# A change to a kernel

A Trainium2 kernel in Tile for eight cores. Each change is traced through the code before it is run; then its result is given, and at the end why.

## The inputs

From the reference program:

~~~python
D_MODEL = 1024
BATCH = 1
SEQ = 512
DEPTH = 2
N_MIXERS = 2
ATTN_PAIRS = ((128, 1), (512, 4), (2048, 16))
N_ATTN_GROUPS = len(ATTN_PAIRS)
HEADS_PER_GROUP = 8
HEAD_DIM = D_MODEL // HEADS_PER_GROUP
ATTN_WIDTH = HEADS_PER_GROUP * HEAD_DIM
QKV_WIDTH = N_ATTN_GROUPS * 3 * ATTN_WIDTH
N_ALIBI_HEADS = N_ATTN_GROUPS * HEADS_PER_GROUP
Q_BLOCK = 128
POOL_WINDOWS = (2, 4, 8, 16)
POOL_GROUPS = len(POOL_WINDOWS)
POOL_GROUP_DIM = D_MODEL // POOL_GROUPS
D_FF = ((8 * D_MODEL + 3 * 256 - 1) // (3 * 256)) * 256
N_ATTN_LAYERS = (DEPTH + 1) // 2
N_POOL_LAYERS = DEPTH // 2
RMS_EPS = 1e-6
kernel_name = "dilated_attn_pool_hybrid_trunk"
_drawn_inputs = setup_float32
def setup_float32(seed: int = 0) -> dict:
    key = jax.random.key(0)
    ks = jax.random.split(key, 13)
    f32 = jnp.float32
    nA, nP = N_ATTN_LAYERS, N_POOL_LAYERS
    return {
        "x": jax.random.normal(ks[0], (BATCH, SEQ, D_MODEL), f32),
        "attn_norm": 1.0 + 0.02 * jax.random.normal(ks[1], (nA, D_MODEL), f32),
        "w_qkv": jax.random.normal(ks[2], (nA, D_MODEL, QKV_WIDTH), f32) * D_MODEL ** -0.5,
        "w_attn_out": jax.random.normal(ks[3], (nA, ATTN_WIDTH, D_MODEL), f32) * ATTN_WIDTH ** -0.5,
        "pool_norm": 1.0 + 0.02 * jax.random.normal(ks[4], (nP, D_MODEL), f32),
        "w_pool_in": jax.random.normal(ks[5], (nP, D_MODEL, D_MODEL), f32) * D_MODEL ** -0.5,
        "w_pool_group": jax.random.normal(ks[6], (nP, POOL_GROUPS, POOL_GROUP_DIM, POOL_GROUP_DIM), f32) * POOL_GROUP_DIM ** -0.5,
        "pool_scale": 0.5 + 0.1 * jax.random.normal(ks[7], (nP, D_MODEL), f32),
        "ffn_norm": 1.0 + 0.02 * jax.random.normal(ks[8], (DEPTH, D_MODEL), f32),
        "w_ffn_gate_up": jax.random.normal(ks[9], (DEPTH, D_MODEL, 2 * D_FF), f32) * D_MODEL ** -0.5,
        "w_ffn_down": jax.random.normal(ks[10], (DEPTH, D_FF, D_MODEL), f32) * D_FF ** -0.5,
        "final_norm": 1.0 + 0.02 * jax.random.normal(ks[11], (D_MODEL,), f32),
    }
def setup_float32(seed=0):
    import zlib
    import numpy as np
    out = dict(_drawn_inputs(seed))
    spreads = {}
    factors = {'attn_norm': 4.712, 'pool_norm': 7.691, 'ffn_norm': 2.917, 'final_norm': 2.83}
    for name, (base, spread) in spreads.items():
        noise = np.random.default_rng([zlib.crc32(name.encode()), seed]).standard_normal(out[name].shape)
        drawn = base * np.exp(spread * noise) if base else spread * noise
        out[name] = __import__('jax').numpy.asarray(drawn.astype(out[name].dtype))
    for name, factor in factors.items():
        out[name] = (out[name] * factor).astype(out[name].dtype)
    return out
def setup_inputs():
    return {k: jnp.asarray(v).astype(jnp.bfloat16) for k, v in setup_float32(0).items()}
~~~

## The kernel

This version passes the check below.

~~~python
import numpy as np
import ml_dtypes
import concourse.bass as bass
import concourse.tile as tile
from concourse import mybir
BF = mybir.dt.bfloat16
F32 = mybir.dt.float32
F32R = mybir.dt.float32r
ALU = mybir.AluOpType
ACTF = mybir.ActivationFunctionType
AX = mybir.AxisListType
GROUP = [list(range(8))]
CORES = ("core_a", "core_b", "hbm")
EPS = 1e-6
ENG = mybir.EngineType
NEG = -1.0e30
def input_shard_spec():
    return {
        "w_attn_out": (None, None, CORES),
        "w_ffn_down": (None, None, CORES),
        "ffn_norm": (None, CORES),
        "pool_norm": (None, CORES),
        "pool_scale": (None, CORES),
    }
def _token_order():
    s = np.arange(128)
    return 4 * (s % 32) + s // 32
def _tables():
    bf = ml_dtypes.bfloat16
    tok = _token_order()
    c_bf = np.eye(128, dtype=np.float32).astype(bf)
    slopes = np.exp2(-8.0 * np.arange(1, 25, dtype=np.float32) / 24).reshape(3, 8)
    sl = np.zeros((8, 128, 3), np.float32)
    for h in range(8):
        sl[h, :, :] = slopes[:, h][None, :]
    q = tok
    dist = np.full((128, 2, 4, 128), NEG, np.float32)
    for v in range(2):
        d = 128 + q[:, None] - q[None, :]
        dist[:, v, 1] = np.where(d <= 128, -d, NEG)
        d = q[:, None] - q[None, :]
        dist[:, v, 2] = np.where(d >= 0, -d, NEG)
        for slot, n in ((0, 2 + v), (3, v)):
            i = 32 * n + q // 4
            j = np.arange(64)
            dd = i[:, None] - j[None, :]
            dist[:, v, slot, 0:64] = np.where(dd >= 0, -4.0 * dd, NEG)
            same = (i[:, None] - j[None, :]) % 4 == 0
            dist[:, v, slot, 64:128] = np.where((dd >= 0) & same, -4.0 * dd, NEG)
    dist = dist.reshape(128, 1024).astype(bf)
    band = np.zeros((8, 128, 3, 128), np.float32)
    for core in range(8):
        w = (2, 4, 8, 16)[core // 2]
        for kind in range(3):
            off = 128 if kind == 2 else 0
            lag = off + q[None, :] - q[:, None]
            cnt = np.minimum(q + 1, w) if kind == 0 else np.full(128, w)
            mat = ((lag >= 0) & (lag < w)) / cnt[None, :].astype(np.float32)
            mat = mat - (lag == 0)
            band[core, :, kind, :] = mat
    band = band.astype(bf)
    return c_bf, sl, dist, band
def kernel(tc, ins, outs):
    from contextlib import ExitStack
    nc = tc.nc
    pid = nc.partition_id()
    c_bf_np, sl_np, dist_np, band_np = _tables()
    t_bf = nc.inline_tensor(c_bf_np, name="t_bf")
    t_sl = nc.inline_tensor(sl_np, name="t_sl")
    t_dist = nc.inline_tensor(dist_np, name="t_dist")
    t_band = nc.inline_tensor(band_np, name="t_band")
    x_d = ins["x"][0]
    out_d = outs[0][0]
    wq_d = ins["w_qkv"][0].rearrange("(k p) (b c) -> p k b c", p=128, b=9)
    wo_d = ins["w_attn_out"][0].rearrange("(k p) c -> p k c", p=128)
    wpi_d = ins["w_pool_in"][0].rearrange("(k p) c -> p k c", p=128)
    wpg_d = ins["w_pool_group"][0].rearrange("g (k p) c -> p g k c", p=128)
    wgu_d = [ins["w_ffn_gate_up"][l].rearrange("(k p) (u c) -> p k u c", p=128, u=2) for l in range(2)]
    wd_d = [ins["w_ffn_down"][l].rearrange("(r i) c -> i r c", r=8) for l in range(2)]
    J_ROWS = (128, 128, 96)
    with ExitStack() as ctx:
        sb = ctx.enter_context(tc.sbuf_pool(name="sb", bufs=1))
        wk = ctx.enter_context(tc.sbuf_pool(name="wk", bufs=2))
        ps = ctx.enter_context(tc.psum_pool(name="ps", bufs=1))
        def bank(shape, dtype=F32, name="mm"):
            return ps.tile(shape, dtype, name=name, tag="mm", bufs=8)
        ident_b = sb.tile([128, 128], BF, name="ident_b")
        ident_f = sb.tile([128, 128], F32, name="ident_f")
        ones_r = sb.tile([128, 128], F32R, name="ones_r")
        ones_b = sb.tile([128, 256], BF, name="ones_b")
        slp = sb.tile([128, 3], F32, name="slp")
        dist = sb.tile([128, 2, 4, 128], BF, name="dist", tag="XD")
        bias = sb.tile([128, 2, 4, 128], F32, name="bias")
        band = sb.tile([128, 3, 128], BF, name="band")
        g_rows = sb.tile([8, 128], BF, name="g_rows")
        g_attn_f = sb.tile([128, 8], F32, name="g_attn_f")
        gv_b = sb.tile([128, 4], BF, name="gv_b")
        gv = sb.tile([128, 5], F32, name="gv")
        gfin = sb.tile([128, 128], BF, name="gfin")
        expo = sb.tile([128, 8], F32, name="expo")
        x_nat = [sb.tile([128, 1024], BF, name=f"x_nat{n}", tag=f"X{n}" if n else "weffx") for n in range(4)]
        x_own = sb.tile([128, 4, 128], BF, name="x_own")
        wf = {
            b: sb.tile([128, 8, 128], F32R, name=f"wf{b}", tag=f"W{2 * (b // 3) + b % 3}") for b in (0, 1, 3, 4, 6, 7)
        }
        wv = [sb.tile([128, 8, 128], BF, name=f"wv{g}") for g in range(3)]
        wo = sb.tile([128, 8, 128], BF, name="wo")
        wgu = [[[sb.tile([128, 4, 352], BF, name=f"wgu{l}{u}{a}", tag=f"W{2 * u + a}" if l else f"G{2 * u + a}") for a in range(2)] for u in range(2)] for l in range(2)]
        wd = [[sb.tile([128, 8, 128], BF, name=f"wd{l}{j}", tag=(f"W{4 + j}" if j < 2 else "D3") if l else f"D{j}") for j in range(3)] for l in range(2)]
        wpi = [sb.tile([128, 4, 256], BF, name=f"wpi{a}", tag="XD" if a else "X1") for a in range(2)]
        wpg = sb.tile([128, 2, 128], BF, name="wpg")
        xT = [sb.tile([128, 8, 256], BF, name=f"xT{h}") for h in range(2)]
        xTf = [sb.tile([128, 8, 256], F32R, name=f"xTf{h}") for h in range(2)]
        o_own = [sb.tile([128, 256], BF, name=f"o_own{h}") for h in range(2)]
        o_all = [sb.tile([128, 8, 256], BF, name=f"o_all{h}") for h in range(2)]
        res = [sb.tile([128, 512], F32, name=f"res{s}") for s in range(3)]
        resg = [sb.tile([128, 512], F32, name=f"resg{s}", tag="resg") for s in range(2)]
        xg = [[sb.tile([128, 256], BF, name=f"xg{s}{h}") for h in range(2)] for s in range(3)]
        xa = [[sb.tile([128, 8, 256], BF, name=f"xa{s}{h}") for h in range(2)] for s in range(2)]
        xa.append(xa[0])
        ssc = [[sb.tile([128, 2], F32, name=f"ssc{s}{h}") for h in range(2)] for s in range(3)]
        ssa = [[sb.tile([128, 8, 2], F32, name=f"ssa{s}{h}") for h in range(2)] for s in range(3)]
        hT = [[[sb.tile([128, 256], BF, name=f"hT{l}{h}{j}", tag=f"hT{h}{j}") for j in range(3)] for h in range(2)] for l in range(2)]
        hA = [[[sb.tile([128, 8, 256], BF, name=f"hA{h}{j}") for j in range(3)] for h in range(2)]]
        hA.append(hA[0])
        fin = [sb.tile([128, 72], F32, name=f"fin{n}") for n in range(4)]
        fina = [sb.tile([128, 8, 72], F32, name=f"fina{n}") for n in range(4)]
        shared = [t[:] for t in o_all]
        for h in range(2):
            shared += [xa[s][h][:] for s in range(2)] + [ssa[s][h][:] for s in range(3)]
            shared += [hA[0][h][j][:] for j in range(3)]
        shared += [t[:] for t in fina]
        n_sems = 2 + 6 + 6 + 12 + 4
        cc = ctx.enter_context(tc.collective(replica_groups=GROUP, shared_outs=shared, sems=n_sems))
        ctx.enter_context(tc.manual_schedule(engines={ENG.PE, ENG.Activation, ENG.DVE, ENG.Pool, ENG.SP}))
        sem_it = iter(cc.sems)
        def gather(dst, src):
            sem = next(sem_it)
            inc = cc.remote_dma_broadcast_einops(dst, src, remote_sem=sem, repeat="R p f -> S p R f")
            cc.wait_inc(sem, inc, acquire=[dst])
        st = {}
        def load_x(n):
            nc.sync.dma_start(
                out=x_nat[n][:], in_=x_d[128 * n : 128 * n + 128, :].rearrange("(i c) d -> c i d", c=4)
            )
        def load_wq(b):
            src = wq_d[:, :, b, bass.ds(pid * 128, 128)]
            if b % 3 == 2:
                nc.sync.dma_start(out=wv[b // 3][:], in_=src)
            else:
                st[b] = wk.tile([128, 8, 128], BF, name="wst", tag="y", bufs=4)
                nc.sync.dma_start(out=st[b][:], in_=src)
        def conv(b):
            nc.gpsimd.tensor_copy(wf[b][:], st[b][:])
        def load_ffn(l):
            for u in range(2):
                for a in range(2):
                    nc.sync.dma_start(
                        out=wgu[l][u][a][:],
                        in_=wgu_d[l][:, 4 * a : 4 * a + 4, u, bass.ds(pid * 352, 352)],
                    )
            for j in range(3):
                rows = J_ROWS[j]
                nc.sync.dma_start(out=wd[l][j][0:rows], in_=wd_d[l][128 * j : 128 * j + rows])
        load_x(0)
        nc.scalar.dma_start(out=ident_b[:], in_=t_bf[:, :])
        nc.scalar.dma_start(out=g_rows[:], in_=ins["attn_norm"][0].rearrange("(k p) -> k p", p=128))
        load_x(1)
        load_wq(0)
        load_x(2)
        load_wq(1)
        load_x(3)
        load_wq(3)
        load_wq(4)
        nc.vector.memset(ones_b[:], 1.0)
        nc.vector.tensor_copy(ones_r[:], ones_b[:, 0:128])
        nc.gpsimd.memset(expo[:], -0.5)
        nc.scalar.preload_act_table(ACTF.Exp)
        def warm(n):
            w = bank([128, 256])
            for _ in range(n):
                nc.tensor.matmul(w[:], lhsT=ones_b[:, 0:128], rhs=ones_b[:], start=True, stop=True)
        def rstd_cols(dst, sumsq, cols):
            t = wk.tile([128, 8], F32, name="rs_t")
            nc.vector.tensor_scalar(t[:, 0:cols], sumsq, 1.0 / 1024, EPS, ALU.mult, ALU.add)
            nc.gpsimd.tensor_tensor(dst, t[:, 0:cols], expo[:, 0:cols], ALU.pow)
        def rows_diag(rcol):
            dg = wk.tile([128, 2, 128], F32R, name="dg")
            for n in range(2):
                nc.vector.tensor_scalar(dg[:, n], ident_f[:], rcol[:, n : n + 1], None, ALU.mult)
            return dg
        def rows_mm(dst, dg):
            pr = bank([128, 256])
            nc.tensor.matmul(pr[:], lhsT=ones_r[:], rhs=dg[:].rearrange("p n t -> p (n t)"), start=True, stop=True)
            nc.scalar.copy(dst, pr[:])
        ss0 = sb.tile([128, 4], F32, name="ss0")
        r0 = sb.tile([128, 4], F32, name="r0")
        rb0 = [sb.tile([128, 256], F32, name=f"rb0{h}") for h in range(2)]
        def x_square(n):
            junk = wk.tile([128, 1024], BF, name="junk", tag="y", bufs=4)
            nc.scalar.activation(junk[:], x_nat[n][:], ACTF.Square, accum_out=ss0[:, n : n + 1])
        def x_transpose(n):
            h, lo = n // 2, 128 * (n % 2)
            pt = bank([128, 8, 128], BF)
            for k in range(8):
                nc.tensor.transpose(pt[:, k, :], x_nat[n][:, 128 * k : 128 * k + 128], ident_b[:])
            nc.vector.tensor_tensor(
                xTf[h][:, :, lo : lo + 128], pt[:],
                g_attn_f[:].unsqueeze(2).to_broadcast([128, 8, 128]), ALU.mult,
            )
        def x_rstd(h):
            rstd_cols(r0[:, 2 * h : 2 * h + 2], ss0[:, 2 * h : 2 * h + 2], 2)
        def x_norm(h, lo, hi, eng):
            eng.tensor_tensor(
                xT[h][:, lo:hi, :], xTf[h][:, lo:hi, :].bitcast(F32),
                rb0[h][:].unsqueeze(1).to_broadcast([128, hi - lo, 256]), ALU.mult,
            )
        qT = [[sb.tile([128, 256], F32R if g == 0 else F32, name=f"qT{g}{h}") for h in range(2)] for g in range(3)]
        kT = [[sb.tile([128, 256], F32R if g == 0 else F32, name=f"kT{g}{h}") for h in range(2)] for g in range(3)]
        v0 = [sb.tile([128, 2, 128], BF, name=f"v0{h}") for h in range(2)]
        v12 = [sb.tile([128, 4, 128], BF, name=f"v12{h}") for h in range(2)]
        def qk_mm(g, j, h):
            acc = bank([128, 256])
            w = wf[3 * g + j]
            for k in range(8):
                nc.tensor.matmul(acc[:], lhsT=w[:, k, :], rhs=xTf[h][:, k, :], start=(k == 0), stop=(k == 7))
            return acc
        def qk_evac(g, j, h, acc):
            if j == 0:
                nc.vector.scalar_tensor_tensor(qT[g][h][:], acc[:], 128.0 ** -0.5, rb0[h][:], ALU.mult, ALU.mult)
            else:
                nc.vector.tensor_tensor(kT[g][h][:], acc[:], rb0[h][:], ALU.mult)
        def qk(g, h):
            for j in range(2):
                qk_evac(g, j, h, qk_mm(g, j, h))
        def v_first(h):
            acc = bank([128, 2, 128])
            for n in range(2):
                for k in range(8):
                    nc.tensor.matmul(
                        acc[:, n, :], lhsT=xT[h][:, k, 128 * n : 128 * n + 128], rhs=wv[0][:, k, :],
                        start=(k == 0), stop=(k == 7),
                    )
            nc.scalar.copy(v0[h][:], acc[:])
        def v_rest(h, eng_copy):
            acc = bank([128, 4, 128])
            for c in range(4):
                for k in range(8):
                    for g in (1, 2):
                        for n in range(2):
                            at = 64 * (g - 1) + 32 * n
                            nc.tensor.matmul(
                                acc[at : at + 32, c, :], lhsT=xT[h][:, k, 128 * n + 32 * c : 128 * n + 32 * c + 32],
                                rhs=wv[g][:, k, :], start=(k == 0), stop=(k == 7), tile_position=(0, at),
                            )
            eng_copy(v12[h][:], acc[:])
        def s_mm(n):
            h, lo = n // 2, 128 * (n % 2)
            first = {0: 2, 1: 1, 2: 0, 3: 0}[n]
            s = bank([128, 4, 128])
            q0 = qT[0][h][:, lo : lo + 128]
            if first <= 1:
                m = n - 1
                nc.tensor.matmul(
                    s[:, 1, :], lhsT=q0, rhs=kT[0][m // 2][:, 128 * (m % 2) : 128 * (m % 2) + 128], start=True, stop=True
                )
            nc.tensor.matmul(s[:, 2, :], lhsT=q0, rhs=kT[0][h][:, lo : lo + 128], start=True, stop=True)
            for slot, kh in ((3, h), (0, 0)):
                if slot == 0 and first > 0:
                    continue
                for g in (1, 2):
                    for c in range(4):
                        keys = kT[g][kh][:].rearrange("p (n c i) -> p n c i", n=2, c=4)[:, :, c, :]
                        nc.tensor.matmul(
                            s[32 * c : 32 * c + 32, slot, 64 * (g - 1) : 64 * g],
                            lhsT=qT[g][h][:, lo + 32 * c : lo + 32 * c + 32], rhs=keys, start=True, stop=True,
                            tile_position=(0, 32 * c),
                        )
            return s, slice(first, 4)
        def s_exp(n, s, sl):
            sneg = wk.tile([128, 4, 128], F32, name="sneg", tag="y", bufs=4)
            nmax = wk.tile([128, 1], F32, name="nmax")
            den = wk.tile([128, 1], F32, name="den")
            prob = wk.tile([128, 4, 128], BF, name="prob")
            nc.vector.tensor_tensor(sneg[:, sl, :], s[:, sl, :], bias[:, n % 2, sl, :], ALU.add)
            nc.vector.tensor_reduce(nmax[:], sneg[:, sl, :], AX.XY, ALU.max, negate=True)
            nc.scalar.activation(prob[:, sl, :], sneg[:, sl, :], ACTF.Exp, bias=nmax[:], accum_out=den[:])
            return prob, den, sl
        def s_norm(prob, den, sl):
            nc.vector.reciprocal(den[:], den[:])
            nc.vector.tensor_scalar(prob[:, sl, :], prob[:, sl, :], den[:], None, ALU.mult)
        def p_transpose(prob, den, sl):
            pt = bank([128, 4, 128], BF)
            pT = wk.tile([128, 4, 128], BF, name="pT")
            for t in range(sl.start, 4):
                nc.tensor.transpose(pt[:, t, :], prob[:, t, :], ident_b[:])
            nc.scalar.copy(pT[:, sl, :], pt[:, sl, :])
            return pT
        def pv_mm(n, o, pT, first):
            h, lo = n // 2, 128 * (n % 2)
            ops = [(o[:, lo : lo + 128], v0[h][:, n % 2, :], pT[:, 2, :])]
            if first <= 1:
                ops.append((o[:, lo : lo + 128], v0[(n - 1) // 2][:, (n - 1) % 2, :], pT[:, 1, :]))
            for slot, kh in ((3, h), (0, 0)):
                if slot == 0 and first > 0:
                    continue
                for c in range(4):
                    at = lo + 32 * c
                    ops.append((o[:, at : at + 32], v12[kh][:, c, :], pT[:, slot, 32 * c : 32 * c + 32]))
            for i, (dst, l, r) in enumerate(ops):
                nc.tensor.matmul(dst, lhsT=l, rhs=r, start=(i == 0), stop=(i == len(ops) - 1), skip_group_check=True)
        rcol = [[sb.tile([128, 2], F32, name=f"rcol{s}{h}") for h in range(2)] for s in range(3)]
        rrow = {
            (s, h): sb.tile([128, 256], F32, name=f"rrow{s}{h}", tag=f"rrow{h}") for s in (0, 2) for h in range(2)
        }
        def publish(s, h, acc):
            hs = slice(256 * h, 256 * h + 256)
            x_new = res[s][:, hs]
            if s == 0:
                nc.vector.tensor_scalar(xg[s][h][:], acc[:], gv[:, 0:1], None, ALU.mult)
            else:
                scale = gv[:, 1:2] if s == 1 else gv[:, 4:5]
                nc.vector.scalar_tensor_tensor(xg[s][h][:], acc[:], scale, resg[s - 1][:, hs], ALU.mult, ALU.add)
            gather(xa[s][h][:], xg[s][h][:])
            if s == 0:
                nc.vector.tensor_copy(x_new, acc[:])
            elif s == 1:
                nc.vector.tensor_tensor(x_new, acc[:], res[0][:, hs], ALU.add)
            else:
                nc.vector.scalar_tensor_tensor(x_new, acc[:], gv[:, 3:4], res[1][:, hs], ALU.mult, ALU.add)
            sq = wk.tile([128, 256], BF, name="sq")
            nc.scalar.activation(sq[:], x_new, ACTF.Square)
            if s < 2:
                nc.scalar.activation(resg[s][:, hs], x_new, ACTF.Copy, scale=gv[:, s + 1 : s + 2])
            return sq
        def send_ss(s, h, sq):
            pc = bank([128, 2])
            for n in range(2):
                nc.tensor.matmul(pc[:, n : n + 1], lhsT=sq[:, 128 * n : 128 * n + 128], rhs=ones_b[:, 0:1], start=True, stop=True)
            nc.vector.tensor_copy(ssc[s][h][:], pc[:])
            gather(ssa[s][h][:], ssc[s][h][:])
        def stats(s, h):
            tot = wk.tile([128, 2], F32, name="tot")
            nc.vector.tensor_reduce(tot[:], ssa[s][h][:].rearrange("p r n -> p n r"), AX.X, ALU.add)
            rstd_cols(rcol[s][h][:], tot[:], 2)
        def w_out(h):
            acc = bank([128, 256])
            for n in range(2):
                nc.tensor.matmul(
                    acc[:, 128 * n : 128 * n + 128], lhsT=x_own[:, 2 * h + n, :], rhs=ident_b[:],
                    start=(n == 0), stop=False, skip_group_check=True,
                )
            for k in range(8):
                nc.tensor.matmul(acc[:], lhsT=wo[:, k, :], rhs=o_all[h][:, k, :], start=False, stop=(k == 7), skip_group_check=True)
            return acc
        def gu_mm(l, h, u, j):
            rows = J_ROWS[j]
            cs = slice(128 * j, 128 * j + rows)
            p = bank([128, 256])
            for k in range(8):
                nc.tensor.matmul(p[0:rows], lhsT=wgu[l][u][k // 4][:, k % 4, cs], rhs=xa[2 * l][h][:, k, :], start=(k == 0), stop=(k == 7))
            return p
        def gu_evac(l, h, j, pg, pu):
            rows = J_ROWS[j]
            r = rrow[2 * l, h]
            gn = wk.tile([128, 256], F32, name="gn")
            sg = wk.tile([128, 256], F32, name="sg")
            nc.vector.tensor_tensor(gn[0:rows], pg[0:rows], r[0:rows], ALU.mult)
            nc.scalar.activation(sg[0:rows], gn[0:rows], ACTF.Silu)
            nc.vector.tensor_tensor(sg[0:rows], sg[0:rows], r[0:rows], ALU.mult)
            nc.vector.tensor_tensor(hT[l][h][j][0:rows], pu[0:rows], sg[0:rows], ALU.mult)
            gather(hA[l][h][j][0:rows], hT[l][h][j][0:rows])
        def gate_up(l, h, after):
            for j in range(3):
                pg = gu_mm(l, h, 0, j)
                pu = gu_mm(l, h, 1, j)
                for f in after.get(j, ()):
                    f()
                gu_evac(l, h, j, pg, pu)
        def down(l, h, between=()):
            acc = bank([128, 256])
            i = 0
            for j in range(3):
                rows = J_ROWS[j]
                for k in range(8):
                    nc.tensor.matmul(acc[:], lhsT=wd[l][j][0:rows, k, :], rhs=hA[l][h][j][0:rows, k, :], start=(i == 0), stop=(i == 23))
                    i += 1
                if j == 0:
                    for f in between:
                        f()
            return acc
        weff = sb.tile([128, 8, 128], BF, name="weff", tag="weffx")
        wpT = [sb.tile([128, 1024], BF, name=f"wpT{c}", tag=f"X{2 + c}") for c in range(2)]
        def fold_transpose(c):
            pt = bank([128, 8, 128], BF)
            for k in range(8):
                nc.tensor.transpose(pt[:, k, :], wpi[k // 4][:, k % 4, 128 * c : 128 * c + 128], ident_b[:])
            nc.scalar.copy(wpT[c][:].rearrange("p (k m) -> p k m", k=8), pt[:])
        def fold_mm(a):
            acc = bank([128, 4, 128])
            for k in range(4):
                for c in range(2):
                    kk = 4 * a + k
                    nc.tensor.matmul(acc[:, k, :], lhsT=wpT[c][:, 128 * kk : 128 * kk + 128], rhs=wpg[:, c, :], start=(c == 0), stop=(c == 1))
            nc.vector.tensor_copy(weff[:, 4 * a : 4 * a + 4, :], acc[:])
        vp = [sb.tile([128, 128], BF, name=f"vp{n}") for n in range(4)]
        def pool_in(h):
            accs = []
            for n in range(2):
                acc = bank([128, 128])
                for k in range(8):
                    nc.tensor.matmul(acc[:], lhsT=xa[1][h][:, k, 128 * n : 128 * n + 128], rhs=weff[:, k, :], start=(k == 0), stop=(k == 7))
                accs.append(acc)
            return accs
        def pool_band(h, accs):
            nc.vector.tensor_scalar(vp[2 * h][:], accs[0][:], rcol[1][h][:, 0:1], None, ALU.mult)
            nc.scalar.activation(vp[2 * h + 1][:], accs[1][:], ACTF.Copy, scale=rcol[1][h][:, 1:2])
            acc = bank([128, 256])
            for n in (2 * h, 2 * h + 1):
                lo = 128 * (n % 2)
                nc.tensor.matmul(acc[:, lo : lo + 128], lhsT=vp[n][:], rhs=band[:, 0 if n == 0 else 1, :], start=True, stop=(n == 0))
                if n > 0:
                    nc.tensor.matmul(acc[:, lo : lo + 128], lhsT=vp[n - 1][:], rhs=band[:, 2, :], start=False, stop=True)
            return acc
        def down_last(n):
            h, lo = n // 2, 128 * (n % 2)
            acc = bank([128, 128])
            nc.tensor.matmul(acc[:], lhsT=res[2][:, 128 * n : 128 * n + 128], rhs=ident_f[:], start=True, stop=False)
            i = 0
            for j in range(3):
                rows = J_ROWS[j]
                for k in range(8):
                    nc.tensor.matmul(acc[:], lhsT=hA[1][h][j][0:rows, k, lo : lo + 128], rhs=wd[1][j][0:rows, k, :], start=False, stop=(i == 23))
                    i += 1
            junk = wk.tile([128, 128], BF, name="junk2")
            nc.scalar.activation(junk[:], acc[:], ACTF.Square, accum_out=fin[n][:, 64:65])
            nc.vector.tensor_tensor(fin[n][:, 0:64].bitcast(BF), acc[:], gfin[:], ALU.mult)
            gather(fina[n][:, :, 0:65], fin[n][:, 0:65])
        def finish(n):
            tot = wk.tile([128, 1], F32, name="ftot")
            rf = wk.tile([128, 1], F32, name="frs")
            nc.vector.tensor_reduce(tot[:], fina[n][:, :, 64], AX.X, ALU.add)
            rstd_cols(rf[:], tot[:], 1)
            y = wk.tile([128, 8, 128], BF, name="y", tag="y", bufs=4)
            nc.vector.tensor_scalar(y[:], fina[n][:, :, 0:64].bitcast(BF), rf[:], None, ALU.mult)
            rows = out_d[128 * n : 128 * n + 128, :].rearrange("(i c) d -> c i d", c=4)
            nc.sync.dma_start(out=rows, in_=y[:].rearrange("p r f -> p (r f)"))
        warm(16)
        pg8 = bank([128, 8], BF)
        nc.tensor.transpose(pg8[:], g_rows[:], ident_b[0:8, 0:8])
        nc.vector.tensor_copy(g_attn_f[:], pg8[:])
        nc.vector.tensor_copy(ident_f[:], ident_b[:])
        x_transpose(0)
        x_square(0)
        x_transpose(1)
        x_square(1)
        conv(0)
        x_rstd(0)
        dg = rows_diag(r0[:, 0:2])
        conv(1)
        load_wq(6)
        load_wq(7)
        warm(6)
        a0 = qk_mm(0, 0, 0)
        x_transpose(2)
        x_square(2)
        rows_mm(rb0[0][:], dg)
        a1 = qk_mm(0, 1, 0)
        qk_evac(0, 0, 0, a0)
        qk_evac(0, 1, 0, a1)
        x_transpose(3)
        x_square(3)
        conv(3)
        x_rstd(1)
        dg = rows_diag(r0[:, 2:4])
        conv(4)
        load_wq(2)
        load_wq(5)
        load_wq(8)
        nc.sync.dma_start(out=slp[:], in_=t_sl[bass.ds(pid, 1), :, :].squeeze(0))
        nc.sync.dma_start(out=dist[:].rearrange("p a b c -> p (a b c)"), in_=t_dist[:, :])
        for n in range(4):
            nc.sync.dma_start(
                out=x_own[:, n, :],
                in_=x_d[128 * n : 128 * n + 128, bass.ds(pid * 128, 128)].rearrange("(i c) d -> c i d", c=4),
            )
        nc.sync.dma_start(out=wo[:], in_=wo_d)
        for i, nm in enumerate((("ffn_norm", 0), ("pool_norm", 0), ("ffn_norm", 1), ("pool_scale", 0))):
            nc.sync.dma_start(out=gv_b[:, i : i + 1], in_=ins[nm[0]][nm[1]].rearrange("(p o) -> p o", o=1))
        load_ffn(0)
        grp = pid // 2
        qk(1, 0)
        rows_mm(rb0[1][:], dg)
        conv(6)
        conv(7)
        x_norm(0, 0, 8, nc.gpsimd)
        qk(0, 1)
        qk(1, 1)
        qk(2, 0)
        nc.vector.tensor_scalar(bias[:, :, 1:3, :], dist[:, :, 1:3, :], slp[:, 0:1], None, ALU.mult)
        for v in range(2):
            nc.vector.tensor_scalar(bias[:, v, 0:4:3, 0:64], dist[:, v, 0:4:3, 0:64], slp[:, 1:2], None, ALU.mult)
            nc.vector.tensor_scalar(bias[:, v, 0:4:3, 64:128], dist[:, v, 0:4:3, 64:128], slp[:, 2:3], None, ALU.mult)
        for a in range(2):
            nc.sync.dma_start(out=wpi[a][:], in_=wpi_d[:, 4 * a : 4 * a + 4, bass.ds(grp * 256, 256)])
        nc.sync.dma_start(
            out=wpg[:], in_=wpg_d[:, bass.ds(grp, 1), :, bass.ds((pid % 2) * 128, 128)].squeeze(1)
        )
        nc.sync.dma_start(out=band[:], in_=t_band[bass.ds(pid, 1), :, :, :].squeeze(0))
        load_ffn(1)
        nc.sync.dma_start(
            out=gfin[:], in_=ins["final_norm"][bass.ds(pid * 128, 128)].partition_broadcast(128)
        )
        s0 = s_mm(0)
        s1 = s_mm(1)
        p0 = s_exp(0, *s0)
        p1 = s_exp(1, *s1)
        s_norm(*p0)
        s_norm(*p1)
        v_first(0)
        qk(2, 1)
        v_rest(0, nc.vector.tensor_copy)
        x_norm(1, 0, 8, nc.gpsimd)
        t0 = p_transpose(*p0)
        t1 = p_transpose(*p1)
        s2 = s_mm(2)
        s3 = s_mm(3)
        o = bank([128, 256])
        pv_mm(0, o, t0, 2)
        pv_mm(1, o, t1, 1)
        nc.vector.tensor_copy(o_own[0][:], o[:])
        gather(o_all[0][:], o_own[0][:])
        p2 = s_exp(2, *s2)
        p3 = s_exp(3, *s3)
        s_norm(*p2)
        s_norm(*p3)
        nc.vector.tensor_copy(gv[:, 0:4], gv_b[:])
        nc.vector.tensor_tensor(gv[:, 4:5], gv[:, 2:3], gv[:, 3:4], ALU.mult)
        v_first(1)
        v_rest(1, nc.vector.tensor_copy)
        t2 = p_transpose(*p2)
        t3 = p_transpose(*p3)
        o = bank([128, 256])
        pv_mm(2, o, t2, 0)
        pv_mm(3, o, t3, 0)
        nc.vector.tensor_copy(o_own[1][:], o[:])
        gather(o_all[1][:], o_own[1][:])
        nc.scalar.preload_act_table(ACTF.Silu)
        sq0 = publish(0, 0, w_out(0))
        fold_transpose(0)
        send_ss(0, 0, sq0)
        fold_transpose(1)
        fold_mm(0)
        fold_mm(1)
        sq1 = publish(0, 1, w_out(1))
        def rows_now(s, h):
            dgs = rows_diag(rcol[s][h])
            return lambda: rows_mm(rrow[s, h][:], dgs)
        stats(0, 0)
        gate_up(0, 0, {0: [rows_now(0, 0), lambda: send_ss(0, 1, sq1)]})
        stats(0, 1)
        gate_up(0, 1, {0: [rows_now(0, 1)]})
        sqa = publish(1, 0, down(0, 0))
        sqb = publish(1, 1, down(0, 1, [lambda: send_ss(1, 0, sqa)]))
        stats(1, 0)
        pin = pool_in(0)
        send_ss(1, 1, sqb)
        sqa = publish(2, 0, pool_band(0, pin))
        stats(1, 1)
        pin = pool_in(1)
        send_ss(2, 0, sqa)
        sqb = publish(2, 1, pool_band(1, pin))
        stats(2, 0)
        gate_up(1, 0, {0: [rows_now(2, 0), lambda: send_ss(2, 1, sqb)]})
        stats(2, 1)
        gate_up(1, 1, {0: [rows_now(2, 1)]})
        for n in range(4):
            down_last(n)
        for n in range(4):
            finish(n)
~~~

## The check

Each version is built for the chip and then run in the instruction-level simulator with its race detector on. The run must end, and the outputs must be finite and agree with the reference within bounds. A version can fail by a data race, a semaphore race, a deadlock, NaN or inf, wrong values, a read of memory that it has not written, or a refusal by the build. The simulator fills memory that was never written with NaN and refuses most reads of bytes that still belong to an earlier tile. Tile gives a tile its slot at its first write; tiles of one tag take their slots in the order in which the code first writes them, while other ready work may be reordered; a deadlock over slots is found when the kernel is built.

## Change 1, to the kernel above

~~~diff
--- before.py
+++ after.py
@@ -59,15 +59,21 @@
             mat = mat - (lag == 0)
             band[core, :, kind, :] = mat
     band = band.astype(bf)
-    return c_bf, sl, dist, band
+    sel = np.zeros((128, 260), np.float32)
+    p = np.arange(128)
+    for n in range(2):
+        sel[:, 128 * n : 128 * n + 128] = (p[:, None] % 32 == p[None, :] % 32) & ((p[None, :] % 64) // 32 == n)
+    sel[:, 256:260] = p[:, None] // 32 == np.arange(4)[None, :]
+    return c_bf, sl, dist, band, sel
 def kernel(tc, ins, outs):
     from contextlib import ExitStack
     nc = tc.nc
     pid = nc.partition_id()
-    c_bf_np, sl_np, dist_np, band_np = _tables()
+    c_bf_np, sl_np, dist_np, band_np, sel_np = _tables()
     t_bf = nc.inline_tensor(c_bf_np, name="t_bf")
     t_sl = nc.inline_tensor(sl_np, name="t_sl")
     t_dist = nc.inline_tensor(dist_np, name="t_dist")
+    t_sel = nc.inline_tensor(sel_np, name="t_sel")
     t_band = nc.inline_tensor(band_np, name="t_band")
     x_d = ins["x"][0]
     out_d = outs[0][0]
@@ -88,6 +94,7 @@
         ident_f = sb.tile([128, 128], F32, name="ident_f")
         ones_r = sb.tile([128, 128], F32R, name="ones_r")
         ones_b = sb.tile([128, 256], BF, name="ones_b")
+        sel = sb.tile([128, 260], F32, name="sel")
         slp = sb.tile([128, 3], F32, name="slp")
         dist = sb.tile([128, 2, 4, 128], BF, name="dist", tag="XD")
         bias = sb.tile([128, 2, 4, 128], F32, name="bias")
@@ -115,7 +122,7 @@
         o_all = [sb.tile([128, 8, 256], BF, name=f"o_all{h}") for h in range(2)]
         res = [sb.tile([128, 512], F32, name=f"res{s}") for s in range(3)]
         resg = [sb.tile([128, 512], F32, name=f"resg{s}", tag="resg") for s in range(2)]
-        xg = [[sb.tile([128, 256], BF, name=f"xg{s}{h}") for h in range(2)] for s in range(3)]
+        xg = [[sb.tile([128, 256], BF, name=f"xg{s}{h}", tag=f"xg{s % 2}{h}") for h in range(2)] for s in range(3)]
         xa = [[sb.tile([128, 8, 256], BF, name=f"xa{s}{h}") for h in range(2)] for s in range(2)]
         xa.append(xa[0])
         ssc = [[sb.tile([128, 2], F32, name=f"ssc{s}{h}") for h in range(2)] for s in range(3)]
@@ -150,18 +157,21 @@
             else:
                 st[b] = wk.tile([128, 8, 128], BF, name="wst", tag="y", bufs=4)
                 nc.sync.dma_start(out=st[b][:], in_=src)
-        def conv(b):
-            nc.gpsimd.tensor_copy(wf[b][:], st[b][:])
-        def load_ffn(l):
-            for u in range(2):
-                for a in range(2):
-                    nc.sync.dma_start(
-                        out=wgu[l][u][a][:],
-                        in_=wgu_d[l][:, 4 * a : 4 * a + 4, u, bass.ds(pid * 352, 352)],
-                    )
-            for j in range(3):
-                rows = J_ROWS[j]
-                nc.sync.dma_start(out=wd[l][j][0:rows], in_=wd_d[l][128 * j : 128 * j + rows])
+        def conv(b, eng=None, lo=0, hi=8):
+            (eng or nc.gpsimd).tensor_copy(wf[b][:, lo:hi, :], st[b][:, lo:hi, :])
+        def load_after(load, inst):
+            tc.add_manual_dep(
+                load.ins, inst.ins.name,
+                mybir.DependencyInfo(mybir.DependencyClass.Sync, mybir.DependencyReason.DATA),
+                reason="keeps the exchange ahead of the load",
+            )
+        def load_gu(l, u, a):
+            return nc.sync.dma_start(
+                out=wgu[l][u][a][:], in_=wgu_d[l][:, 4 * a : 4 * a + 4, u, bass.ds(pid * 352, 352)]
+            )
+        def load_down(l, j):
+            rows = J_ROWS[j]
+            return nc.sync.dma_start(out=wd[l][j][0:rows], in_=wd_d[l][128 * j : 128 * j + rows])
         load_x(0)
         nc.scalar.dma_start(out=ident_b[:], in_=t_bf[:, :])
         nc.scalar.dma_start(out=g_rows[:], in_=ins["attn_norm"][0].rearrange("(k p) -> k p", p=128))
@@ -196,25 +206,33 @@
         ss0 = sb.tile([128, 4], F32, name="ss0")
         r0 = sb.tile([128, 4], F32, name="r0")
         rb0 = [sb.tile([128, 256], F32, name=f"rb0{h}") for h in range(2)]
+        rv12 = [sb.tile([128, 4], F32, name=f"rv12{h}") for h in range(2)]
         def x_square(n):
-            junk = wk.tile([128, 1024], BF, name="junk", tag="y", bufs=4)
-            nc.scalar.activation(junk[:], x_nat[n][:], ACTF.Square, accum_out=ss0[:, n : n + 1])
-        def x_transpose(n):
+            junk = xT[n // 2][:, 4 * (n % 2) : 4 * (n % 2) + 4, :].rearrange("p k t -> p (k t)")
+            nc.scalar.activation(junk, x_nat[n][:], ACTF.Square, accum_out=ss0[:, n : n + 1])
+        def x_transpose(n, k_act):
             h, lo = n // 2, 128 * (n % 2)
             pt = bank([128, 8, 128], BF)
             for k in range(8):
                 nc.tensor.transpose(pt[:, k, :], x_nat[n][:, 128 * k : 128 * k + 128], ident_b[:])
             nc.vector.tensor_tensor(
-                xTf[h][:, :, lo : lo + 128], pt[:],
-                g_attn_f[:].unsqueeze(2).to_broadcast([128, 8, 128]), ALU.mult,
+                xTf[h][:, 0:k_act, lo : lo + 128], pt[:, 0:k_act, :],
+                g_attn_f[:, 0:k_act].unsqueeze(2).to_broadcast([128, k_act, 128]), ALU.mult,
             )
+            for k in range(k_act, 8):
+                nc.scalar.activation(xTf[h][:, k, lo : lo + 128], pt[:, k, :], ACTF.Copy, scale=g_attn_f[:, k : k + 1])
         def x_rstd(h):
             rstd_cols(r0[:, 2 * h : 2 * h + 2], ss0[:, 2 * h : 2 * h + 2], 2)
-        def x_norm(h, lo, hi, eng):
-            eng.tensor_tensor(
-                xT[h][:, lo:hi, :], xTf[h][:, lo:hi, :].bitcast(F32),
-                rb0[h][:].unsqueeze(1).to_broadcast([128, hi - lo, 256]), ALU.mult,
-            )
+        def x_cast(h):
+            nc.scalar.copy(xT[h][:], xTf[h][:].bitcast(F32))
+        def v_scales(h):
+            mk = wk.tile([128, 2, 4], F32, name="mk")
+            for n in range(2):
+                nc.vector.tensor_scalar(mk[:, n], sel[:, 256:260], r0[:, 2 * h + n : 2 * h + n + 1], None, ALU.mult)
+            pv = bank([128, 4])
+            for n in range(2):
+                nc.tensor.matmul(pv[:], lhsT=sel[:, 128 * n : 128 * n + 128], rhs=mk[:, n], start=(n == 0), stop=(n == 1))
+            nc.vector.tensor_copy(rv12[h][:], pv[:])
         qT = [[sb.tile([128, 256], F32R if g == 0 else F32, name=f"qT{g}{h}") for h in range(2)] for g in range(3)]
         kT = [[sb.tile([128, 256], F32R if g == 0 else F32, name=f"kT{g}{h}") for h in range(2)] for g in range(3)]
         v0 = [sb.tile([128, 2, 128], BF, name=f"v0{h}") for h in range(2)]
@@ -241,8 +259,9 @@
                         acc[:, n, :], lhsT=xT[h][:, k, 128 * n : 128 * n + 128], rhs=wv[0][:, k, :],
                         start=(k == 0), stop=(k == 7),
                     )
-            nc.scalar.copy(v0[h][:], acc[:])
-        def v_rest(h, eng_copy):
+            for n in range(2):
+                nc.scalar.activation(v0[h][:, n, :], acc[:, n, :], ACTF.Copy, scale=r0[:, 2 * h + n : 2 * h + n + 1])
+        def v_rest(h):
             acc = bank([128, 4, 128])
             for c in range(4):
                 for k in range(8):
@@ -253,7 +272,9 @@
                                 acc[at : at + 32, c, :], lhsT=xT[h][:, k, 128 * n + 32 * c : 128 * n + 32 * c + 32],
                                 rhs=wv[g][:, k, :], start=(k == 0), stop=(k == 7), tile_position=(0, at),
                             )
-            eng_copy(v12[h][:], acc[:])
+            nc.vector.tensor_tensor(
+                v12[h][:], acc[:], rv12[h][:].unsqueeze(2).to_broadcast([128, 4, 128]), ALU.mult
+            )
         def s_mm(n):
             h, lo = n // 2, 128 * (n % 2)
             first = {0: 2, 1: 1, 2: 0, 3: 0}[n]
@@ -313,14 +334,16 @@
         rrow = {
             (s, h): sb.tile([128, 256], F32, name=f"rrow{s}{h}", tag=f"rrow{h}") for s in (0, 2) for h in range(2)
         }
+        sent = {}
         def publish(s, h, acc):
             hs = slice(256 * h, 256 * h + 256)
             x_new = res[s][:, hs]
             if s == 0:
-                nc.vector.tensor_scalar(xg[s][h][:], acc[:], gv[:, 0:1], None, ALU.mult)
+                xg_inst = nc.vector.tensor_scalar(xg[s][h][:], acc[:], gv[:, 0:1], None, ALU.mult)
             else:
                 scale = gv[:, 1:2] if s == 1 else gv[:, 4:5]
-                nc.vector.scalar_tensor_tensor(xg[s][h][:], acc[:], scale, resg[s - 1][:, hs], ALU.mult, ALU.add)
+                xg_inst = nc.vector.scalar_tensor_tensor(xg[s][h][:], acc[:], scale, resg[s - 1][:, hs], ALU.mult, ALU.add)
+            sent[s, h] = xg_inst
             gather(xa[s][h][:], xg[s][h][:])
             if s == 0:
                 nc.vector.tensor_copy(x_new, acc[:])
@@ -370,13 +393,21 @@
             nc.vector.tensor_tensor(sg[0:rows], sg[0:rows], r[0:rows], ALU.mult)
             nc.vector.tensor_tensor(hT[l][h][j][0:rows], pu[0:rows], sg[0:rows], ALU.mult)
             gather(hA[l][h][j][0:rows], hT[l][h][j][0:rows])
-        def gate_up(l, h, after):
+        def gate_up(l, h, mid, tail):
+            pend = None
             for j in range(3):
                 pg = gu_mm(l, h, 0, j)
+                for f in mid.get(j, ()):
+                    f()
+                if pend:
+                    gu_evac(l, h, *pend)
                 pu = gu_mm(l, h, 1, j)
-                for f in after.get(j, ()):
+                pend = (j, pg, pu)
+                if j > 0 or 1 not in mid:
+                    gu_evac(l, h, *pend)
+                    pend = None
+                for f in tail.get(j, ()):
                     f()
-                gu_evac(l, h, j, pg, pu)
         def down(l, h, between=()):
             acc = bank([128, 256])
             i = 0
@@ -445,39 +476,14 @@
             nc.vector.tensor_scalar(y[:], fina[n][:, :, 0:64].bitcast(BF), rf[:], None, ALU.mult)
             rows = out_d[128 * n : 128 * n + 128, :].rearrange("(i c) d -> c i d", c=4)
             nc.sync.dma_start(out=rows, in_=y[:].rearrange("p r f -> p (r f)"))
-        warm(16)
-        pg8 = bank([128, 8], BF)
-        nc.tensor.transpose(pg8[:], g_rows[:], ident_b[0:8, 0:8])
-        nc.vector.tensor_copy(g_attn_f[:], pg8[:])
-        nc.vector.tensor_copy(ident_f[:], ident_b[:])
-        x_transpose(0)
-        x_square(0)
-        x_transpose(1)
-        x_square(1)
-        conv(0)
-        x_rstd(0)
-        dg = rows_diag(r0[:, 0:2])
-        conv(1)
+        grp = pid // 2
         load_wq(6)
         load_wq(7)
-        warm(6)
-        a0 = qk_mm(0, 0, 0)
-        x_transpose(2)
-        x_square(2)
-        rows_mm(rb0[0][:], dg)
-        a1 = qk_mm(0, 1, 0)
-        qk_evac(0, 0, 0, a0)
-        qk_evac(0, 1, 0, a1)
-        x_transpose(3)
-        x_square(3)
-        conv(3)
-        x_rstd(1)
-        dg = rows_diag(r0[:, 2:4])
-        conv(4)
         load_wq(2)
         load_wq(5)
         load_wq(8)
         nc.sync.dma_start(out=slp[:], in_=t_sl[bass.ds(pid, 1), :, :].squeeze(0))
+        nc.sync.dma_start(out=sel[:], in_=t_sel[:, :])
         nc.sync.dma_start(out=dist[:].rearrange("p a b c -> p (a b c)"), in_=t_dist[:, :])
         for n in range(4):
             nc.sync.dma_start(
@@ -487,57 +493,89 @@
         nc.sync.dma_start(out=wo[:], in_=wo_d)
         for i, nm in enumerate((("ffn_norm", 0), ("pool_norm", 0), ("ffn_norm", 1), ("pool_scale", 0))):
             nc.sync.dma_start(out=gv_b[:, i : i + 1], in_=ins[nm[0]][nm[1]].rearrange("(p o) -> p o", o=1))
-        load_ffn(0)
-        grp = pid // 2
-        qk(1, 0)
-        rows_mm(rb0[1][:], dg)
-        conv(6)
-        conv(7)
-        x_norm(0, 0, 8, nc.gpsimd)
-        qk(0, 1)
-        qk(1, 1)
-        qk(2, 0)
-        nc.vector.tensor_scalar(bias[:, :, 1:3, :], dist[:, :, 1:3, :], slp[:, 0:1], None, ALU.mult)
-        for v in range(2):
-            nc.vector.tensor_scalar(bias[:, v, 0:4:3, 0:64], dist[:, v, 0:4:3, 0:64], slp[:, 1:2], None, ALU.mult)
-            nc.vector.tensor_scalar(bias[:, v, 0:4:3, 64:128], dist[:, v, 0:4:3, 64:128], slp[:, 2:3], None, ALU.mult)
         for a in range(2):
             nc.sync.dma_start(out=wpi[a][:], in_=wpi_d[:, 4 * a : 4 * a + 4, bass.ds(grp * 256, 256)])
         nc.sync.dma_start(
             out=wpg[:], in_=wpg_d[:, bass.ds(grp, 1), :, bass.ds((pid % 2) * 128, 128)].squeeze(1)
         )
+        for u in range(2):
+            for a in range(2):
+                load_gu(0, u, a)
+        for j in range(3):
+            load_down(0, j)
         nc.sync.dma_start(out=band[:], in_=t_band[bass.ds(pid, 1), :, :, :].squeeze(0))
-        load_ffn(1)
         nc.sync.dma_start(
             out=gfin[:], in_=ins["final_norm"][bass.ds(pid * 128, 128)].partition_broadcast(128)
         )
+        warm(16)
+        pg8 = bank([128, 8], BF)
+        nc.tensor.transpose(pg8[:], g_rows[:], ident_b[0:8, 0:8])
+        nc.vector.tensor_copy(g_attn_f[:], pg8[:])
+        nc.vector.tensor_copy(ident_f[:], ident_b[:])
+        x_transpose(0, 5)
+        conv(0, nc.vector, 0, 3)
+        conv(0, None, 3, 8)
+        x_transpose(1, 5)
+        x_square(0)
+        x_square(1)
+        warm(6)
+        a0 = qk_mm(0, 0, 0)
+        conv(1)
+        x_rstd(0)
+        dg = rows_diag(r0[:, 0:2])
+        x_transpose(2, 5)
+        a1 = qk_mm(0, 1, 0)
+        x_square(2)
+        conv(3)
+        x_transpose(3, 5)
+        rows_mm(rb0[0][:], dg)
+        x_square(3)
+        qk_evac(0, 0, 0, a0)
+        qk_evac(0, 1, 0, a1)
+        conv(4)
+        x_rstd(1)
+        dg = rows_diag(r0[:, 2:4])
+        qk(1, 0)
+        rows_mm(rb0[1][:], dg)
+        x_cast(0)
+        conv(6)
+        conv(7)
+        qk(0, 1)
+        qk(1, 1)
+        x_cast(1)
+        qk(2, 0)
+        nc.gpsimd.tensor_scalar(bias[:, :, 1:3, :], dist[:, :, 1:3, :], slp[:, 0:1], None, ALU.mult)
+        for v in range(2):
+            nc.gpsimd.tensor_scalar(bias[:, v, 0:4:3, 0:64], dist[:, v, 0:4:3, 0:64], slp[:, 1:2], None, ALU.mult)
+            nc.gpsimd.tensor_scalar(bias[:, v, 0:4:3, 64:128], dist[:, v, 0:4:3, 64:128], slp[:, 2:3], None, ALU.mult)
         s0 = s_mm(0)
         s1 = s_mm(1)
         p0 = s_exp(0, *s0)
         p1 = s_exp(1, *s1)
+        v_scales(0)
+        v_scales(1)
         s_norm(*p0)
         s_norm(*p1)
+        qk(2, 1)
         v_first(0)
-        qk(2, 1)
-        v_rest(0, nc.vector.tensor_copy)
-        x_norm(1, 0, 8, nc.gpsimd)
+        s2 = s_mm(2)
+        s3 = s_mm(3)
+        v_rest(0)
         t0 = p_transpose(*p0)
         t1 = p_transpose(*p1)
-        s2 = s_mm(2)
-        s3 = s_mm(3)
+        p2 = s_exp(2, *s2)
         o = bank([128, 256])
         pv_mm(0, o, t0, 2)
         pv_mm(1, o, t1, 1)
         nc.vector.tensor_copy(o_own[0][:], o[:])
         gather(o_all[0][:], o_own[0][:])
-        p2 = s_exp(2, *s2)
         p3 = s_exp(3, *s3)
         s_norm(*p2)
         s_norm(*p3)
         nc.vector.tensor_copy(gv[:, 0:4], gv_b[:])
         nc.vector.tensor_tensor(gv[:, 4:5], gv[:, 2:3], gv[:, 3:4], ALU.mult)
         v_first(1)
-        v_rest(1, nc.vector.tensor_copy)
+        v_rest(1)
         t2 = p_transpose(*p2)
         t3 = p_transpose(*p3)
         o = bank([128, 256])
@@ -547,22 +585,33 @@
         gather(o_all[1][:], o_own[1][:])
         nc.scalar.preload_act_table(ACTF.Silu)
         sq0 = publish(0, 0, w_out(0))
+        for u in range(2):
+            for a in range(2):
+                load_after(load_gu(1, u, a), sent[0, 0])
         fold_transpose(0)
         send_ss(0, 0, sq0)
         fold_transpose(1)
+        sq1 = publish(0, 1, w_out(1))
         fold_mm(0)
         fold_mm(1)
-        sq1 = publish(0, 1, w_out(1))
         def rows_now(s, h):
             dgs = rows_diag(rcol[s][h])
             return lambda: rows_mm(rrow[s, h][:], dgs)
+        hold = {}
+        def rows_next(s, h):
+            def f():
+                stats(s, h)
+                hold[s, h] = rows_diag(rcol[s][h])
+            return f
+        def rows_put(s, h):
+            return lambda: rows_mm(rrow[s, h][:], hold[s, h])
         stats(0, 0)
-        gate_up(0, 0, {0: [rows_now(0, 0), lambda: send_ss(0, 1, sq1)]})
-        stats(0, 1)
-        gate_up(0, 1, {0: [rows_now(0, 1)]})
+        gate_up(0, 0, {0: [lambda: send_ss(0, 1, sq1)], 1: [rows_now(0, 0)]}, {1: [rows_next(0, 1)]})
+        gate_up(0, 1, {0: [rows_put(0, 1)]}, {})
         sqa = publish(1, 0, down(0, 0))
-        sqb = publish(1, 1, down(0, 1, [lambda: send_ss(1, 0, sqa)]))
+        acc = down(0, 1, [lambda: send_ss(1, 0, sqa)])
         stats(1, 0)
+        sqb = publish(1, 1, acc)
         pin = pool_in(0)
         send_ss(1, 1, sqb)
         sqa = publish(2, 0, pool_band(0, pin))
@@ -570,11 +619,16 @@
         pin = pool_in(1)
         send_ss(2, 0, sqa)
         sqb = publish(2, 1, pool_band(1, pin))
+        for j in range(3):
+            load_after(load_down(1, j), sent[2, 1])
         stats(2, 0)
-        gate_up(1, 0, {0: [rows_now(2, 0), lambda: send_ss(2, 1, sqb)]})
-        stats(2, 1)
-        gate_up(1, 1, {0: [rows_now(2, 1)]})
-        for n in range(4):
-            down_last(n)
-        for n in range(4):
-            finish(n)
+        gate_up(1, 0, {0: [lambda: send_ss(2, 1, sqb)], 1: [rows_now(2, 0)]}, {1: [rows_next(2, 1)]})
+        gate_up(1, 1, {0: [rows_put(2, 1)]}, {})
+        down_last(0)
+        down_last(1)
+        finish(0)
+        down_last(2)
+        finish(1)
+        down_last(3)
+        finish(2)
+        finish(3)
~~~

### Trace

1. Hunks in diff order.
 - `_tables`, `t_sel`, `sel`: a float32 [128, 260] table and a new SBUF tile.
 - `xg` tag `xg{s % 2}{h}`: s=0 and s=2 share a slot.
 - `conv` gains an engine and a column range. `load_ffn` splits into `load_gu` and `load_down`; `load_after` adds a manual edge.
 - `x_square` writes its junk into `xT`. `x_transpose` splits the bank's readers between Vector and Scalar.
 - `x_norm` becomes `x_cast`, with `v_scales`, `rv12` and scaled evacuations in `v_first` and `v_rest`.
 - `publish` records `sent`; `gate_up` takes `mid` and `tail`.
 - Main body: most SP loads move ahead of compute, bias goes to Pool, s_mm/s_exp are reordered, layer-1 loads come late, `stats(1, 0)` precedes `publish(1, 1)`, and finish interleaves with down_last.

2. Values: the V path. `xT` now holds x·g without rstd. In `v_first`, partition s of `acc[:, n, :]` is slot s of block 2h+n, and `r0[:, 2h+n]` holds that token's rstd in the same slot order as `x_nat`. Correct.
 In `v_rest`, partition m = 64(g-1)+32n+i with column c is slot 32c+i of block n. `v_scales` gives pv[m,c] = sum over n,p of sel[p,128n+m]·[p//32==c]·r0[p,2h+n]. The first factor keeps p%32 = m%32 and n = (m%64)//32, leaving r0[32c+m%32, 2h+n].
 Trial m=37, c=2: n=1, p=69, which is slot 64+5. Correct for both g=1 and g=2. The operands `sel` and `mk` are both F32, as are `res[2]` and `ident_f` in another matmul. One operand of the evacuation is PSUM and the other is SBUF.

3. Who writes before reads? `sel` is loaded on SP; `r0` for both halves is written by both `x_rstd` calls before `v_scales`. `rv12[h]` is written before `v_rest(h)`. `rb0[0]` and `rb0[1]` precede their evacuations. `xT[h]` is fully overwritten by `x_cast(h)` after the squares, both on Scalar, and PE reads only afterwards. The junk slice, 4 rows of 256, makes 1024 contiguous elements. Closed.

4. `x_transpose(n, 5)`: Vector takes k 0..4, Scalar k 5..7 of one bf16 bank. Do the readers collide? The Trainium skill's PSUM page says even two reads in one bank × quadrant collide. Tile serializes two engines on one bank of a tensor, so the reads are ordered. A Scalar Copy with a [128,1] scale is legal; bf16 reads of PSUM are legal. Together the parts write all eight k for each half.

5. Pool: `nc.gpsimd.tensor_scalar(bias..., dist..., slp...)` has only SBUF operands. The three calls cover slots 1:3 and, for each v, slots 0 and 3 in both column halves. The s_exp adds follow as readers. Legal.

6. SP order. Can a load wait for a reader that needs a later load?
 - wst6 and wst7 use tag `y`, bufs=4, after wst 0,1,3,4; they wait for `conv(0)` and `conv(1)`, whose inputs precede them.
 - `wpi[0]` (X1) waits for the transposes and square of `x_nat[1]`, loaded early.
 - `wpi[1]` (XD) waits for bias on Pool, which stands behind conv 6 and 7 and the second pow. These need wst6, wst7, slp, dist and x blocks, all ahead on SP.
 - G and D0..D2 slots are fresh.
 No cycle. Layer-1 W0..W5 loads come after every qk reader.

7. PSUM slots, eight: the early sequence is warm, pg8, pt0, pt1, warm, a0, pt2, a1, pt3, pr. The ninth needs the first warm, already finished; a0 and a1 are evacuated after the tenth, with only a0, pt2, a1, pt3 and pr still in use. Later, s2 waits through s3, v_rest, two transposes before s_exp(2), and s3 further through o: under eight. In `gate_up(0,0)` pg0, pc, pu0, pg1, pr makes five. Fits.

8. `gate_up` by hand, (0,0). j=0: pg0, send_ss, pu0, held. j=1: pg1, rows_mm writes `rrow`, evac 0, pu1, evac 1, then tail stats(0,1) and its diag. j=2: ordinary evac. (0,1): rows_put before the first evac; 1 is not in `mid`, so every j evacuates at once. Each j is evacuated once and each `rrow` precedes its reader. dg has two buffers and `hold` keeps one until rows_put, with no third diag between. Closed.

9. `resg` has one slot for s=0 and s=1: Scalar's write of `resg[1]` in `publish(1,0)` waits for Vector's read of `resg[0]` in `publish(1,1)`. Now `stats(1, 0)` stands ahead of that read on Vector and waits for `ssa[1][0]` from all cores. Does this close a ring? send_ss(1,0) needs `sq`, which Scalar writes before the blocked Copy, then PE and Vector, both free. The pow is on Pool. `down(0,1)` needs Silu results earlier on Scalar. No printed compute line closes a ring. The engine that launches the gather is not printed; a launch queued on Scalar would sit behind the blocked Copy, but nothing printed puts it there.

10. Cross-core reuse. A peer writes `xa[2][0]` = `xa[0][0]` only after rcol[1][0], which needs this core's `ssa[1][0]`; that send's PE work follows all of gate_up(0,0) and (0,1). `hA[1]` writes need `rrow[2,h]`, hence `ssa[2][h]`, sent after both down(0,·). `xg[2][h]` reuses xg[0][h] after ssa[1] from peers that already consumed xa[0][h]; the gather's source read is also an access of the old tile. Gather count is still 2+6+6+12+4 = 30.

11. Space, per partition, rounded to 32 bytes. Old sb: constants, bias and small tiles 9376; x and x_own 9216; W 24576; wv, wo 8192; G 11264; D 8192; wpg 512; xT, xTf 24576; o 9216; res, resg 8192; xg 3072; xa 16384; ssc, ssa 576; hT, hA 27648; fin, fina 10368; ss0, r0, rb0 2112; q,k 12288; v 3072; rcol 192; rrow 2048; vp 1024: 192096. wk: y 8192, dg, prob, pT, gn, sg 2048 each, sq 1024, junk2 512, six small pairs 384: 20352. Total 212448. New: sel 1056 + rv12 64 + mk 64 − xg 1024 = +160, giving 212608. The Trainium skill's SBUF page leaves about 208 KiB, about 212,800. Fits by about 200 bytes.

12. `load_after`: the load is the from-instruction and the sent Vector instruction the target. That instruction precedes the load, and its own inputs need none of these loads. Either reading of the edge is acyclic. finish(0) waits for `fina[0]`, which every core sends before it; down_last(2) behind it is not needed for it.

13. No certain fault was found. The riskiest access is the `resg` wait of step 9, closed on the printed engines by `sq` preceding the Copy; next the margin of about 200 bytes and the operand rules of the builder. The forecast is a pass.

Verdict before the run: it passes the check (chance of passing: 77 in 100).

### Result

The version passed the check.

## Why change 1 passed

A near version read memory that it had not written, or went out of bounds:

~~~text
concourse.bass_interp.WorkerFailure: Worker process crashed during simulation: 1 (exit code 1), 3 (exit code 1), 5 (exit code 1), 7 (exit code 1), 8 (exit code 1)
Worker 1 raised RuntimeError: Attempt to read data for sbuf tensor rrow00_269 (id: 146) accessed memory that's uninitialized
(The other workers' errors are in this exception's `raised`, and on stderr.)
~~~

From that version to this one:

~~~diff
--- before.py
+++ after.py
@@ -395,10 +395,16 @@
             gather(hA[l][h][j][0:rows], hT[l][h][j][0:rows])
         def gate_up(l, h, mid, tail):
+            pend = None
             for j in range(3):
                 pg = gu_mm(l, h, 0, j)
                 for f in mid.get(j, ()):
                     f()
+                if pend:
+                    gu_evac(l, h, *pend)
                 pu = gu_mm(l, h, 1, j)
-                gu_evac(l, h, j, pg, pu)
+                pend = (j, pg, pu)
+                if j > 0 or 1 not in mid:
+                    gu_evac(l, h, *pend)
+                    pend = None
                 for f in tail.get(j, ()):
                     f()
~~~

The easiest place to break was the order of `rrow` inside `gate_up`. In this version `rows_now(0, 0)` and `rows_now(2, 0)` sit in `mid` under key 1, so the row `rrow[s, h]` is written only in the trip j=1. `gu_evac` reads it through `r = rrow[2 * l, h]`.

The near version called `gu_evac(l, h, j, pg, pu)` in every trip, so trip j=0 read `rrow00` before any instruction had written it. Its message names that tile: "rrow00_269 ... accessed memory that's uninitialized". Program order decides here: a read traced ahead of the first write has no producer to wait for.

The repaired lines hold trip 0 back. `if j > 0 or 1 not in mid:` is false at j=0 for h=0, so `pend = (0, pg, pu)` survives. At j=1 the loop over `mid.get(j, ())` runs `rows_mm(rrow[s, h][:], dgs)` first, and only then `if pend:` evacuates trip 0. For h=1, `mid` has only key 0: `rows_put` writes the row in trip 0 before the evacuation of that trip. Layer 1 follows the same pattern, and there the tag `rrow{h}` gives the new tile the slot of layer 0, whose readers are already traced.

On a chip. No chip run of this version is shown, and a pass in the simulator leaves that open.

The trace in hindsight. Step 8 decided it: it ran both halves trip by trip and found each `rrow` written before its reader. Step 7's counts hold: "gate_up(0,0) pg0, pc, pu0, pg1, pr makes five" is right, and so is "The ninth needs the first warm": its list of ten has pt2 seventh, a1 eighth, pt3 ninth and pr tenth, so pt3 takes the first warm's slot and pr takes pg8's. The pass settles the space doubt of step 11 and the ring of step 9, which rested on the unprinted engine of the gather's launch; `cc.wait_inc` itself, as called here, executes nothing and holds no engine. Step 12 left the manual edge's direction open; the build accepted it.

To carry over. When a change moves the producer of a tile to a later loop trip, run the first trip by hand and check that every reader of that tile is deferred past the write, for each set of arguments the loop is called with.
